# A change to a kernel

A Trainium2 kernel in Tile. Each change is traced through the code before it is run; then its result is given, and at the end why.

## The inputs

From the reference program:

~~~python
D_MODEL = 1024
BATCH = 1
SEQ = 256
DEPTH = 2
BLOCK = 128
NORM_EPS = 1e-6
SWA_WINDOW = 128
SWA_HEADS = 4
SWA_KV_HEADS = 2
SWA_HEAD_DIM = 64
CONV_WIDTH = 256
CONV_K = 3
MLA_HEADS = 4
MLA_Q_RANK = 256
MLA_KV_RANK = 128
MLA_NOPE_DIM = 64
MLA_ROPE_DIM = 32
MLA_V_DIM = 64
ROPE_THETA = 10000.0
SB_HEADS = 4
SB_HEAD_DIM = 64
GROUP_WIDTH = 256
N_GROUPS = 4
D_MIX = GROUP_WIDTH * N_GROUPS
A_Q = SWA_HEADS * SWA_HEAD_DIM
A_KV = SWA_KV_HEADS * SWA_HEAD_DIM
SB_W = SB_HEADS * SB_HEAD_DIM
IN_SIZES = (A_Q, A_KV, A_KV,
            CONV_WIDTH, CONV_WIDTH, CONV_WIDTH,
            MLA_Q_RANK, MLA_KV_RANK, MLA_ROPE_DIM,
            SB_W, SB_W, SB_W,
            D_MIX)
D_IN = int(sum(IN_SIZES))
SPLIT_IDX = [int(v) for v in np.cumsum(IN_SIZES)[:-1]]
N_META = 16
DN_HEADS = 4
DN_DK = 128
DN_DV = 128
DN_KEY = DN_HEADS * DN_DK
DN_VAL = DN_HEADS * DN_DV
CONV_W = 4
CHUNK = 64
SA_HEADS = 8
SA_DH = 64
SA_W = SA_HEADS * SA_DH
IDX_HEADS = 8
IDX_DH = 64
K_MAX = 256
def setup_inputs(seed=0):
    out = dict(first_inputs(seed))
    for name, value in second_inputs(seed + 1).items():
        if name != "x":
            out[name + "_2"] = value
    return out
def setup_inputs(seed=0):
    import zlib
    import numpy as np
    out = dict(_drawn_inputs(seed))
    spreads = {}
    factors = {'attn_sinks': 2.828,
     'conv_b': 4.582,
     'mla_q_norm': 2.947,
     'dn_norm_g_2': 8.0,
     'b_grp_2': 8.0,
     'b_rtr_2': 7.144}
    for name, (base, spread) in spreads.items():
        noise = np.random.default_rng([zlib.crc32(name.encode()), seed]).standard_normal(out[name].shape)
        drawn = base * np.exp(spread * noise) if base else spread * noise
        out[name] = __import__('jax').numpy.asarray(drawn.astype(out[name].dtype))
    for name, factor in factors.items():
        out[name] = (out[name] * factor).astype(out[name].dtype)
    return out
~~~

## The kernel

This version passes the check below. Parts that the changes do not touch are left out, as marked.

~~~python
import numpy as np
import concourse.bass as bass
import concourse.tile as tile
from concourse import mybir
F = mybir.dt.float32
FR = mybir.dt.float32r
BF = mybir.dt.bfloat16
I32 = mybir.dt.int32
AF = mybir.ActivationFunctionType
OP = mybir.AluOpType
AX = mybir.AxisListType
PSUM = bass.MemoryType.PSUM
NEG = -1.0e30
D = 1024
TM1 = 256
CAP = 64
MAIN = 64
EPS = 1e-6
WARM0 = 20
ASIDE = ({0: (), 1: (), 2: ()}, {1: (), 2: (1,)})
EARLY = (0, 0), (1, 1)
FIRSTW = 3
PIECE = 512
WARM2 = 24, 10, 10
WARM1 = 8
GORD = (1, 3, 2, 0)
SEQ = (1, "conv", 3, 2, 0)
# ... lines 28 to 39 left out
    same = (j // 64) == (i // 64)
# ... lines 41 to 66 left out
_C = _consts()
MASKS = ["lt", "causal_neg", "window_neg", "dn_a", "dn_l", "lev1", "lev2", "lev4", "lev8", "lev16", "lev32", "lev1t", "ident"]
FIRST = ["freq", "eps6", "one", "ident"]
# ... lines 70 to 73 left out
NFIRST = sum(_COFF[_k][1] for _k in FIRST)
CONST = np.concatenate([_C[_k] for _k in _COFF], 1)
CMASK = np.concatenate([_C[_k] for _k in MASKS], 1)
# ... lines 77 to 89 left out
TT = ((0, 16), (16, 144), (144, 272))
ALPHA = float((2.0 * 2) ** 0.25)
def _cols(w, idx):
    return w[:, idx].reshape(8, 128, len(idx)).transpose(1, 0, 2).reshape(128, -1)
# ... lines 94 to 142 left out
def host2(inp):
# ... lines 144 to 148 left out
    order = ["iq", "dk", "dq", "dv", "dz", "sk", "sq", "sv"]
# ... lines 150 to 169 left out
    out["w2e"] = f("w2").reshape(2, 32, 2, 128, 1024).transpose(0, 1, 3, 2, 4).reshape(2, 32, 128, 2048)
    return {k: np.ascontiguousarray(v) for k, v in out.items()}
class K:
    def __init__(self, tc, ins, outs):
        self.tc, self.nc, self.ins, self.outs = tc, tc.nc, ins, outs
        self.flip = 0
        self.ring = 4
        self.ring2 = 11
    def c(self, name):
        o, n = _COFF[name]
        return self.cst[:, o:o + n]
    def b(self, name):
        o = MASKS.index(name) * 128
        return self.mask[:, o:o + 128]
    def ps(self, tag="ps"):
        return self.pp.tile([128, 512], F, name=tag, tag=tag, bufs=4)
    def sb(self, pool):
        def make(shape, name, dt=F, tag=None, bufs=1):
            n = int(np.prod(shape[1:])) * (2 if dt == BF else 4) * bufs
            self.rec[tag or name] = max(n, self.rec.get(tag or name, 0))
            return pool.tile(shape, dt, name=name, tag=tag or name, bufs=bufs)
        self.rec = {}
        return make
    def evac(self, out, in_, eng=None):
        nc = self.nc
        if eng is None:
            self.flip ^= 1
            eng = "a" if self.flip else "v"
        if eng == "a":
            nc.scalar.copy(out, in_)
        else:
            nc.vector.tensor_copy(out, in_)
    def setup(self, ctx):
        nc, tc = self.nc, self.tc
        self.cp = ctx.enter_context(tc.tile_pool(name="const", bufs=1))
        self.wp = ctx.enter_context(tc.tile_pool(name="wring", bufs=1))
        self.rp = ctx.enter_context(tc.tile_pool(name="resid", bufs=1))
        x = [self.rp.tile([128, 1024], F, name=f"x{t}", tag=f"h{t + 1}") for t in range(2)]
        self.pp = ctx.enter_context(tc.tile_pool(name="psum", bufs=4, space=PSUM))
        self.cst = self.cp.tile([128, CONST.shape[1]], F, name="cst")
        self.pos_i = self.cp.tile([128, 2], I32, name="pos_i")
        self.vec1 = [self.cp.tile([128, V1N], F, name=f"vec1_{l}") for l in range(2)]
        self.vec2 = [self.cp.tile([128, V2N], F, name=f"vec2_{l}") for l in range(2)]
# ... lines 213 to 218 left out
        self.h0 = self.rp.tile([128, 1024], F, name="h0", tag="h0")
        self.junk = self.cp.tile([128, 512], BF, name="junk")
        self.ident = self.c("ident")
        self.mask = self.cp.tile([128, CMASK.shape[1]], BF, name="mask")
        self.identb, self.causb, self.windb = self.b("ident"), self.b("causal_neg"), self.b("window_neg")
        self.onesb = self.cp.tile([128, 128], BF, name="onesb")
        nc.vector.memset(self.onesb, 1.0)
        self.zerob = self.cp.tile([128, 128], BF, name="zerob")
        nc.vector.memset(self.zerob, 0.0)
        self.mhalf = self.cp.tile([128, 8], F, name="mhalf")
        nc.vector.memset(self.mhalf, -0.5)
        return x
    def warm(self, n):
        p = self.ps().rearrange("p (i c) -> p i c", i=4)
        for i in range(n):
            m = self.nc.tensor.matmul(p, self.zerob, self.zerob[:, None, :].to_broadcast([128, 4, 128]), start=True, stop=True)
            self.tc.keep_in_program_order(m)
    def late(self, raw):
        nc = self.nc
        nc.sync.dma_start(self.cst[:, NFIRST:], self.ins["cst"][:, NFIRST:])
        nc.sync.dma_start(self.vec1[1], self.ins["vec1"][1])
        nc.sync.dma_start(self.h0[:16], self.ins["meta"])
        for l in range(2):
            nc.sync.dma_start(self.vec2[l], self.ins["vec2"][l])
        nc.sync.dma_start(raw, self.ins["cmask"])
        nc.vector.tensor_copy(self.mask, raw)
    def wtile(self, src, cols, k=8):
        w = self.wp.tile([128, 2048], F, name="w", tag="w", bufs=self.ring)
        self.nc.sync.dma_start(w[:, :k * cols], src)
        return w[:, :k * cols].rearrange("p (k c) -> p k c", k=k)
    def wsplit(self, sb, src, cols, k=8, tags=None, aside=0):
        nc = self.nc
        n = k * cols
        w = self.wp.tile([128, 2048], F, name="w", tag="w", bufs=self.ring)
# ... lines 253 to 267 left out
        return v(hi), v(lo)
    def act_set(self, name):
        return self.tc.keep_in_program_order(self.nc.scalar.preload_act_table_set(name)).ins
    def rsqrt(self, out, in_, scale, eps, mul=1.0):
        nc = self.nc
        nc.scalar.activation(out, in_, AF.Ln, bias=self.c(eps)[:in_.shape[0]], scale=scale)
        nc.scalar.activation(out, out, AF.Exp, scale=-0.5)
    def rope_tables1(self, tmp):
        nc = self.nc
        self.cs1 = self.cp.tile([128, 2, 2, 16], F, name="cs1")
# ... lines 278 to 300 left out
    def block1(self, x):
        with self.tc.tile_pool(name="act1", bufs=1, reuse_waits="tile") as ap:
# ... lines 303 to 320 left out
    def sums1(self, sb, x, t):
        ss = sb([128, 2], "ss", bufs=2)
        for hf in range(2):
            self.nc.scalar.activation(sb([128, 512], "junkx", BF, tag="bc"), x[t][:, hf * 512:(hf + 1) * 512], AF.Square,
                                      accum_out=ss[:, hf:hf + 1])
        return ss
    def rs1(self, sb, ss, n=128, eps=EPS):
        nc = self.nc
        b = sb([128, 1], "rsb", bufs=3)[:n]
        nc.vector.tensor_scalar(b, ss[:n, 0:1], 1.0 / D, eps, op0=OP.mult, op1=OP.add)
        rs = sb([128, 1], "rs", bufs=3)[:n]
        nc.scalar.activation(rs, ss[:n, 1:2], AF.Ln, bias=b, scale=1.0 / D)
        nc.scalar.activation(rs, rs, AF.Exp, scale=-0.5)
        return rs
    def scale1(self, sb, x, t, first=False):
        ss = self.sums1(sb, x, t)
        if first:
            rs = sb([128, 1], "rs", bufs=3)
            self.nc.gpsimd.tensor_add(rs, ss[:, 0:1], ss[:, 1:2])
            self.rpow(rs, rs, 1.0 / D, EPS)
        else:
            rs = self.rs1(sb, ss)
        hn = sb([128, 1024], "hn", tag="k4", bufs=4)
        for q in range(2):
            c = slice(q * 512, (q + 1) * 512)
            self.nc.vector.tensor_scalar(hn[:, c], x[t][:, c], rs, None, op0=OP.mult)
        return hn
    def pre1(self, sb, l, t, hn):
# ... lines 349 to 363 left out
    def layer1(self, l, x, sb):
# ... lines 365 to 368 left out
        V = lambda k, i=0: vec[:, V1OFF[k] + i:V1OFF[k] + i + 1]
# ... lines 370 to 390 left out
        def fm(u, half, p=None):
            w = unit(u)
            p = self.ps("mm")[:, :256] if p is None else p
            c = slice(half * 128, half * 128 + 128)
            for j, (a, b) in enumerate(((w[0], hh), (w[0], hl), (w[1], hh))):
                for k in range(8):
                    nc.tensor.matmul(p, a[:, k, c], b[:, k], start=j == 0 and k == 0, stop=j == 2 and k == 7)
            return p
        def tm(u, t, n):
            w = unit(u)
            p = self.ps("mm")[:, :n]
            s = slice(t * 128, (t + 1) * 128)
            for j, (a, b) in enumerate(((hh, w[0]), (hl, w[0]), (hh, w[1]))):
                for k in range(8):
                    nc.tensor.matmul(p, a[:, k, s], b[:, k], start=j == 0 and k == 0, stop=j == 2 and k == 7)
            return p
# ... lines 407 to 450 left out
        def gate(g):
            p = self.ps("mm")
            for i in range(2):
                fm(9 + g, i, p[:, i * 256:(i + 1) * 256])
                if i:
                    self.silu(sg[:, 2 * g:2 * g + 2].rearrange("p i q -> p (i q)"), p, sb([128, 512], "ge"))
                yield
            here.add(("g", g))
# ... lines 459 to 475 left out
        yh, yl = sb([128, 8, 256], "yh", FR), sb([128, 8, 256], "yl", FR)
# ... lines 477 to 491 left out
        def wait(*names):
            while not all(n in here for n in names):
                yield
# ... lines 495 to 515 left out
        def softmax(t, ps, scale, sinks):
            P = (k4("P1") if t else k2("P0")).rearrange("p (h k) -> p h k", h=4)
# ... lines 518 to 520 left out
            nm = sb([128, 4], "nm", bufs=4)
# ... lines 522 to 566 left out
        def attend():
# ... lines 568 to 603 left out
            for i in range(2):
                H = slice(i, 4, 2)
# ... lines 606 to 642 left out
            for hp in range(2):
                H = slice(2 * hp, 2 * hp + 2)
# ... lines 645 to 672 left out
            def c_terms(h):
                r = slice(64 * (h % 2), 64 * (h % 2) + 64)
                return [(qn[r, h // 2], kn[r, h // 2]), (qr[r, h // 2], kr[r])]
# ... lines 676 to 695 left out
            def a_terms(h):
                r = slice(64 * (h // 2), 64 * (h // 2) + 64)
                return [(aq[r, h % 2], ak[r])]
# ... lines 699 to 706 left out
        def norms():
            for g in GORD:
                yield from wait(g, ("g", g))
                finish(g)
                yield
# ... lines 712 to 718 left out
        gm = self.wp.tile([128, 2048], F, name="gm", tag="w", bufs=self.ring) if l else None
# ... lines 720 to 723 left out
        acc = {}
        def out(t, us, groups):
            for g in groups:
                for u in us:
                    hf = u // 2
                    if (t, hf) not in acc:
                        acc[t, hf] = self.ps("mm")
                    o = acc[t, hf][:, (u % 2) * 256:(u % 2 + 1) * 256]
                    w = unit(f"o{u}")
                    s = slice(t * 128, (t + 1) * 128)
                    for j, (a, b) in enumerate(((yh, w[0]), (yl, w[0]), (yh, w[1]))):
                        for k in (2 * g, 2 * g + 1):
                            nc.tensor.matmul(o, a[:, k, s], b[:, k], start=u % 2 == 0 and (g, j, k) == (GORD[0], 0, 2 * g),
                                             stop=u % 2 == 1 and (g, j, k) == (GORD[-1], 2, 2 * g + 1))
        def sums(t, hf, ss):
            p = acc[t, hf]
            nc.scalar.activation(self.junk, p, AF.Square, accum_out=ss[:, hf:hf + 1])
            nc.vector.tensor_mul(mx[t][:, hf * 512:(hf + 1) * 512], p, gpost[:, hf * 512:(hf + 1) * 512])
        def add(t, ss):
            rs = self.rs1(small, ss)
            for hf in range(2):
                c = slice(hf * 512, (hf + 1) * 512)
                nc.vector.scalar_tensor_tensor(x[t][:, c], mx[t][:, c], rs, x[t][:, c], op0=OP.mult, op1=OP.add)
        small = self.small if l else sb
        ssq = [small([128, 2], "ssq", bufs=2) for _ in range(2)]
        for us, groups in (((0, 1), GORD[:2]), ((2, 3), GORD[:2]), ((0, 1), GORD[2:3]), ((2, 3), GORD[2:3]),
                           ((0, 1), GORD[3:]), ((2, 3), GORD[3:])):
# ... lines 751 to 765 left out
        def post():
            sums(1, 0, ssq[1])
            add(1, ssq[1])
        return post
    def silu(self, out, p, e):
        nc = self.nc
        nc.scalar.activation(e, p, AF.Exp, scale=-1.0)
        nc.scalar.activation(e, e, AF.Ln, bias=self.c("one")[:e.shape[0]])
        nc.scalar.activation(e, e, AF.Exp, scale=-1.0)
        nc.vector.tensor_mul(out, e, p)
    def rpow(self, out, in_, scale, eps):
        nc = self.nc
        n = in_.shape[0]
        nc.gpsimd.tensor_scalar(out, in_, scale, eps, op0=OP.mult, op1=OP.add)
        nc.gpsimd.tensor_tensor(out, out, self.mhalf[:n, :in_.shape[1]], op=OP.pow)
    def rows(self, dst, l, name):
        src = self.ins["rows2"]
        off = src.offset + (l * 4 + ROWS2.index(name)) * 1024
        self.nc.scalar.dma_start(dst, bass.AP(tensor=src.tensor, offset=off, ap=[[0, 128], [512, 2], [1, 512]]))
        return [dst[:, 0], dst[:, 1]]
    def turned(self, h, tiles):
        res = {}
        for t in tiles:
            n = TT[t][1] - TT[t][0]
            for q in range(2):
                p = res[t, q] = self.ps()
                for c in range(4):
                    self.nc.tensor.transpose(p[:, c * 128:c * 128 + n], h[t][:n, (4 * q + c) * 128:(4 * q + c + 1) * 128],
                                             self.ident[:n, :n])
        return res
    def transposed(self, dst, h, tiles, lo=None, eng=None, got=None):
        nc = self.nc
        for (t, q), p in (got or self.turned(h, tiles)).items():
            a, b = TT[t]
            v = p.rearrange("p (c n) -> p c n", c=4)[:, :, :b - a]
            o = dst[:, 4 * q:4 * q + 4, a:b]
            if lo is None:
                self.evac(o, v, eng)
            else:
                nc.scalar.copy(o, v)
                nc.vector.tensor_sub(lo[:, 4 * q:4 * q + 4, a:b], v, o.bitcast(F))
    def spreads(self, u, s, n, load=False):
        nc = self.nc
        nm, q = s[:n, 2:3], s[:, 3:5]
        nc.vector.tensor_scalar(nm, s[:n, 0:1], s[:n, 1:2], -1.0 / D, op0=OP.add, op1=OP.mult)
        for hf in range(2):
            nc.scalar.activation(self.junk[:n], u[hf][:n], AF.Square, bias=nm, accum_out=q[:n, hf:hf + 1])
        return nm, self.rs1(self.small, q, n, 1e-5)
    def layernorm(self, items, g, b):
        nc = self.nc
        todo = []
        for out, u, s, n, (nm, rs), aside in items:
            v, o = [x[:n] for x in u], [out[:n, hf * 512:(hf + 1) * 512] for hf in range(2)]
            for hf in aside:
                nb = s[:n, 5:6]
                nc.gpsimd.tensor_mul(nb, nm, rs)
                nc.scalar.activation(v[hf], v[hf], AF.Identity, bias=nb, scale=rs)
                nc.gpsimd.tensor_mul(v[hf], v[hf], g[hf][:n])
                nc.gpsimd.tensor_add(o[hf], v[hf], b[hf][:n])
            todo.append((v, o, n, nm, rs, aside))
        for v, o, n, nm, rs, aside in todo:
            for hf in range(2):
                if hf not in aside:
                    nc.vector.scalar_tensor_tensor(v[hf], v[hf], nm, g[hf][:n], op0=OP.add, op1=OP.mult)
            for hf in range(2):
                if hf not in aside:
                    nc.vector.scalar_tensor_tensor(o[hf], v[hf], rs, b[hf][:n], op0=OP.mult, op1=OP.add)
    def block2(self, l, h):
        from contextlib import ExitStack
        last = l == 1
        with ExitStack() as ctx:
            ap = ctx.enter_context(self.tc.tile_pool(name=f"act2_{l}", bufs=1, reuse_waits="tile"))
            h1 = self.attn2(l, h, ap, last)
        with ExitStack() as ctx:
            ap = ctx.enter_context(self.tc.tile_pool(name=f"moe_{l}", bufs=1, reuse_waits="tile"))
            post = self.moe(l, h1, ap, last)
        post()
        return h1
    def attn2(self, l, h, ap, last):
        nc = self.nc
        sb = self.sb(ap)
        for tag, w, bufs in (("d2", 512, 16), ("d2m", 64, 10), ("s272", 275, 12), ("P", 432, 2), ("PT", 384, 2), ("sv", 1536, 1),
                             ("bias1", 136, 1), ("bias2", 136, 1), ("ki", 272, 1), ("misc", 272, 1), ("sml", 48, 1), ("ex", 36, 1),
                             ("m8", 8, 4), ("whi0", 2048, 1), ("wlo0", 2048, 1), ("hh", 2176, 1),
                             ("yh", 1088, 1), ("oh", 1088, 1), ("ol", 1088, 1), ("qi", 1088, 1), ("whi1", 2048, 1),
                             ("wlo1", 2048, 1), ("hl", 2176, 1), ("zo", 2176, 1), ("skq", 2176, 1), ("qkv", 3264, 1)):
            sb([128, w], tag, bufs=bufs)
        vec = self.vec2[l]
        V = lambda k, i=0, n=1: vec[:, V2OFF[k] + i:V2OFF[k] + i + n]
        self.lg = self.cp.tile([128, 3, 36], F, name="lg", tag="lg", bufs=1)
# ... lines 856 to 879 left out
        def proj(p, name, i):
            w = unit(name, i // 2)
            c = slice((i % 2) * 128, (i % 2) * 128 + (80 if name == "misc" else 128))
            for j, (a, x) in enumerate(((w[0], hh), (w[0], hl), (w[1], hh))):
                for k in range(8):
                    nc.tensor.matmul(p, a[:, k, c], x[:, k], start=j == 0 and k == 0, stop=j == 2 and k == 7)
        def fm(name, i):
            p = self.ps("mm")[:, :272]
            proj(p, name, i)
            return p
# ... lines 890 to 916 left out
        nc.scalar.activation(ga, ga, AF.Exp, scale=-1.0)
# ... lines 918 to 923 left out
        def decays():
            p = self.ps()
            for i, m in enumerate(("tri_in", "blk", "top", "bot")):
                w = self.c(m) if i < 2 else self.c(m).to_broadcast([128, 128])
                if i < 2:
                    nc.tensor.matmul(p[:16, 4 * i:4 * i + 4], w[:16, :16], gg[:16, 0], start=True, stop=True)
                nc.tensor.matmul(p[:, 8 + 8 * i:16 + 8 * i], w, gg[:, 1:3].rearrange("p t h -> p (t h)"), start=True, stop=True)
            nc.vector.tensor_copy(gc[:16, 0].rearrange("p a h -> p (a h)"), p[:16, 0:8])
            nc.vector.tensor_copy(gc[:, 1:3], p[:, 8:24].rearrange("p (a t h) -> p t a h", a=2, t=2))
            nc.scalar.activation(egl, p[:, 24:40].rearrange("p (c t h) -> p t c h", c=2, t=2), AF.Exp)
# ... lines 934 to 938 left out
        def squares(i):
            c = (4, 5, 6, 7, 0, 1, 2, 3)[i]
            sq = s272("sqk")
            nc.scalar.activation(sq, qkv[:, c], AF.Square)
            nc.tensor.matmul(pss[:8, :272], self.c("pick")[:, 7 - c:15 - c], sq, start=i == 0, stop=i == 7)
# ... lines 944 to 969 left out
        q0 = 16 if last else 0
        nq = 272 - q0
        def delta():
# ... lines 973 to 999 left out
            def tile_(t):
# ... lines 1001 to 1012 left out
                E = l4("dE")
# ... lines 1014 to 1016 left out
                DA, DL = l4("DA"), l4("DL")
# ... lines 1018 to 1026 left out
                AT, LT = DA, DL
# ... lines 1028 to 1032 left out
                X, XT = l4("dX"), l4("dXT")
# ... lines 1034 to 1044 left out
                while s <= top:
# ... lines 1046 to 1048 left out
                    M = l4("dM")
                    nc.vector.tensor_mul(M[:n, :, :n], hv(pm, n)[:n], bc(f"lev{s}"))
                    yield
                    if s < top:
# ... lines 1053 to 1057 left out
                        X = X2
# ... lines 1059 to 1063 left out
                    XT = XT2
# ... lines 1065 to 1095 left out
            S = None
            for t, (a, b) in enumerate(TT):
# ... lines 1098 to 1103 left out
                for c in range(2 if t else 1):
# ... lines 1105 to 1114 left out
                    if not (t == 2 and c == 1):
# ... lines 1116 to 1125 left out
                        S = S2
# ... lines 1127 to 1144 left out
        yh = big("yh", "yh", FR)
        oh, ol = big("oh", "oh", FR), big("ol", "ol", FR)
        def select():
            rcos, rsin = self.c("rcos"), self.c("rsin")
            def rope(dst, p):
                raw = s272("raw")
                self.evac(raw, p, "a")
                q = self.ps("mm")
                nc.tensor.matmul(q[:, :272], self.c("swap"), raw, start=True, stop=True)
                t = s272("rt")
                nc.vector.tensor_mul(t, q[:, :272], rsin)
                nc.gpsimd.tensor_mul(raw, raw, rcos)
                nc.vector.tensor_add(dst, raw, t)
# ... lines 1158 to 1223 left out
            OFF = {0: 416, 1: 0, 2: 144}
            def probs(hd):
                hp, r = hd // 2, slice(64 * (hd % 2), 64 * (hd % 2) + 64)
                P = sb([128, 432], "P", bufs=2)
# ... lines 1228 to 1244 left out
            P = probs(0)
            for hd in range(8):
# ... lines 1247 to 1260 left out
                PT = sb([128, 384], "PT", bufs=2)
                PM = s272("PM", 16)
# ... lines 1263 to 1271 left out
                P = nxt
            self.yl = yl
        order = (1, 2) if last else (1, 2, 0)
        acc = {}
        def out(hf, t, parts):
            a, b = TT[t]
            n = b - a
            p = acc[hf, t]
            for part in parts:
                hi, lo = (yh, self.yl) if part else (oh, ol)
                for g in range(2):
                    w = unit("wo", 2 * hf + g)
                    for j, (x, ww) in enumerate(((hi, 0), (lo, 0), (hi, 1))):
                        for k in range(4):
                            nc.tensor.matmul(p[:n, g * 256:(g + 1) * 256], x[:, k, a:b], w[ww][:, 4 * part + k],
                                             start=part == 0 and g == 0 and j == 0 and k == 0,
                                             stop=part == 1 and g == 1 and j == 2 and k == 3)
                        yield
        def early():
            for t in order:
                acc[0, t] = self.ps()
                yield from out(0, t, (0,))
# ... lines 1294 to 1296 left out
        first = run[0]
# ... lines 1298 to 1312 left out
        g1, b1 = self.rows(gb[:, 0:2], l, "ln1_g_2"), self.rows(gb[:, 2:4], l, "ln1_b_2")
# ... lines 1314 to 1316 left out
        def logits(t):
            a, b = TT[t]
            self.transposed(hT, h, [t], eng="a")
            yield
            p = self.ps()
            for k in range(8):
                nc.tensor.matmul(p[:b - a, :36], hT[:, k, a:b], wr[:, k], start=k == 0, stop=k == 7)
            nc.vector.tensor_add(self.lg[:b - a, t], p[:b - a, :36], V("brt", 0, 36)[:b - a])
            yield
        turn = {t: logits(t) for t in order}
        us = {t: sb([128, 6], "lnu_s", bufs=3) for t in order}
        for hf in range(2):
            for t in order:
                n = TT[t][1] - TT[t][0]
                if hf:
                    acc[hf, t] = self.ps("mm")
                for i, _ in enumerate(out(hf, t, (0, 1) if hf else (1,))):
                    if hf and t == 0 and i == 2:
                        next(turn[1])
                p = acc[hf, t]
                c = slice(hf * 512, (hf + 1) * 512)
                nc.vector.scalar_tensor_tensor(u[t][hf][:n], h[t][:n, c], ALPHA, p[:n], op0=OP.mult, op1=OP.add,
                                               accum_out=us[t][:n, hf:hf + 1])
                if hf:
                    self.layernorm([(h[t], u[t], us[t], n, self.spreads(u[t], us[t], n), ())], g1, b1)
        for t in order:
            for _ in turn[t]:
                pass
        return h
    def moe(self, l, h, ap, last):
        nc = self.nc
        sb = self.sb(ap)
        tiles = (1, 2) if last else (0, 1, 2)
        T = len(tiles)
        q0 = 16 if last else 0
        nr = self.ring2
        seq = [0]
        def wunit(src, cols, k):
            u = seq[0]
            seq[0] += 1
            u -= FIRSTW
            if u >= 0 and u % (nr + self.ring) < nr:
                w = sb([128, 2048], f"w2r{u % (nr + self.ring)}")
            else:
                w = self.wp.tile([128, 2048], F, name="w", tag="w", bufs=self.ring)
            self.tc.keep_in_program_order(nc.sync.dma_start(w, src))
            return w.rearrange("p (k c) -> p k c", k=k)
        for i in range(nr):
            sb([128, 2048], f"w2r{i}")
        lg = self.lg[:, 3 - T:]
        part = {}
# ... lines 1368 to 1380 left out
        S = lambda nm, n=None, dt=F: sb([128, T] + ([n] if n else []), nm, dt)
        wide = lambda x, n: x[:, :, None].to_broadcast([128, T, n])
        def first_max(x, n, m, at, hot):
            nc.vector.tensor_reduce(m, x, axis=AX.X, op=OP.max)
            c = S(f"rcand{n}", n)
            nc.vector.tensor_tensor(c, x, m[:, :, None].to_broadcast([128, T, n]), op=OP.is_equal)
            nc.vector.scalar_tensor_tensor(c, c, -64.0, iota(n), op0=OP.mult, op1=OP.add)
            nc.vector.tensor_reduce(at, c, axis=AX.X, op=OP.min)
            nc.vector.tensor_tensor(hot, c, at[:, :, None].to_broadcast([128, T, n]), op=OP.is_equal)
# ... lines 1390 to 1397 left out
        mk, at = S("rmk", 2), S("rat", 2)
# ... lines 1399 to 1433 left out
        nc.vector.scalar_tensor_tensor(code, wide(ga, 2), 8.0, at, op0=OP.mult, op1=OP.add)
        nc.vector.tensor_scalar(code, code, 512.0, 64.0 * 9 * 512 - 1, op0=OP.mult, op1=OP.add)
        rk = S("rrk", 32)
        nc.vector.scalar_tensor_tensor(rk, P4[:, :T], 1.0, sel, op0=OP.add, op1=OP.mult)
        rkm = {t: rk[:, j] for j, t in enumerate(tiles)}
        if not last:
            r2 = sb([48, 32], "rrk2")
            nc.vector.tensor_copy(r2, rk[:48, 0])
            nc.vector.tensor_copy(r2[32:48], rk[:16, 0])
            rkm[0] = r2
        rows = {0: 48, 1: 128, 2: 128}
        order = [t for t in (1, 2, 0) if t in tiles]
        def onehot(g):
            OH = {}
            for t in order:
                n = rows[t]
                OH[t] = sb([n, 4, CAP], f"OH{t}", FR, bufs=2)
                nc.vector.tensor_tensor(OH[t], self.c("i64")[:n, None, :].to_broadcast([n, 4, CAP]),
                                        rkm[t][:n, 4 * g:4 * g + 4, None].to_broadcast([n, 4, CAP]), op=OP.is_equal)
            return OH
        OH0 = onehot(0)
        self.count(sb, P4[:, T])
# ... lines 1456 to 1460 left out
        R = sb([128, 4, 272], "rowsR")
        def spread():
            for r in range(4):
                p = self.ps()
                for j, t in enumerate(tiles):
                    a, b = TT[t]
                    n = b - a
                    src = (code if r < 2 else gate)[:n, j, r % 2:r % 2 + 1]
                    nc.tensor.matmul(p[:, a:b], src.to_broadcast([n, 128]), self.ident[:n, :n], start=j == 0, stop=j == T - 1)
                self.evac(R[:, r, q0:], p[:, q0:272])
        acc = h
        pend = []
        fresh = [True]
        sums = {t: self.small([128, 6], "lns", bufs=3) for t in tiles}
        spread2 = {}
        halves = lambda x: [x[:, :512], x[:, 512:]]
        def flush(final=False):
            for t in order:
                a, b = TT[t]
                n = b - a
                for hf in range(2):
                    p = self.ps()
                    for j, (ot, ys) in enumerate(pend):
                        for m in range(2):
                            nc.tensor.matmul(p, ot[:, a:a + 128], ys[hf][m], start=j == 0 and m == 0,
                                             stop=j == len(pend) - 1 and m == 1)
                    c = slice(hf * 512, (hf + 1) * 512)
                    if fresh[0]:
                        nc.vector.scalar_tensor_tensor(acc[t][:n, c], h[t][:n, c], ALPHA, p[:n], op0=OP.mult, op1=OP.add)
                    else:
                        nc.vector.scalar_tensor_tensor(acc[t][:n, c], acc[t][:n, c], 1.0, p[:n], op0=OP.mult, op1=OP.add,
                                                       accum_out=sums[t][:n, hf:hf + 1])
                if final:
                    spread2[t] = self.spreads(halves(acc[t]), sums[t], n)
            fresh[0] = False
            pend.clear()
        def load13(i):
            return [[wunit(self.ins["w13"][l, 2 * i + s, :, q * 2048:(q + 1) * 2048], 512, 4) for q in range(2)]
                    for s in range(2)]
        def load2(i):
            return [wunit(self.ins["w2e"][l, 2 * i + s], 1024, 2) for s in range(2)]
        for g in range(8):
            OH = onehot(g) if g else OH0
            passes = [(x, OH[t]) for t in order for x in part[t]]
            xg = sb([128, 8, 4 * CAP], "xg", bufs=2)
            for k in range(0, 8, 2):
                p = self.ps()
                for kk in range(2):
                    for i, (x, o) in enumerate(passes):
                        nc.tensor.matmul(p[:, kk * 256:(kk + 1) * 256], x[:, (k + kk) * 128:(k + kk + 1) * 128],
                                         o.rearrange("p e c -> p (e c)"), start=i == 0, stop=i == len(passes) - 1)
                self.evac(xg[:, k:k + 2].rearrange("p k c -> p (k c)"), p)
            def first(pr, hook=None):
                i = 2 * g + pr
                w13 = load13(i)
                ph = self.ps("mm")
                for k in range(8):
                    if k == 4 and hook:
                        hook()
                    for s in range(2):
                        nc.tensor.matmul(ph[64 * s:64 * s + 64], xg[:, k, (2 * pr + s) * CAP:(2 * pr + s + 1) * CAP],
                                         w13[s][k // 4][:, k % 4], start=k == 0, stop=k == 7)
                ident = self.c("slot")[:, i:i + 1]
                ot = sb([128, 272], "ot", FR, bufs=3)
                o1 = sb([128, 272], "o1", bufs=2)
                gs = sb([128, 2], "gs", bufs=2)
                for k in range(2):
                    nc.vector.scalar_tensor_tensor(o1[:, q0:], R[:, k, q0:], ident, R[:, 2 + k, q0:], op0=OP.is_equal,
                                                   op1=OP.mult, accum_out=gs[:, k:k + 1])
                nc.vector.tensor_add(gs[:, 0:1], gs[:, 0:1], gs[:, 1:2])
                nc.vector.tensor_scalar(o1[:, q0:], R[:, 0, q0:], ident, None, op0=OP.is_equal)
                nc.vector.scalar_tensor_tensor(ot[:, q0:272], R[:, 1, q0:], ident, o1[:, q0:], op0=OP.is_equal, op1=OP.add)
                hid = sb([128, 256], "hid", bufs=2)
                nc.scalar.activation(hid, ph[:, :256], AF.Silu)
                nc.vector.scalar_tensor_tensor(hid, hid, gs[:, 0:1], ph[:, 256:], op0=OP.mult, op1=OP.mult)
                return ot, hid
            def turn(hid):
                p = self.ps()
                for f in range(2):
                    nc.tensor.transpose(p[:, f * 128:(f + 1) * 128], hid[:, f * 128:(f + 1) * 128], self.ident)
                hidT = sb([128, 2, 128], "hidT", bufs=2)
                self.evac(hidT.rearrange("p f c -> p (f c)"), p[:, :256], "a")
                return hidT
            def second(pr, ot, hidT, hook=None):
                w2 = load2(2 * g + pr)
                ys = []
                for hf in range(2):
                    if hf and hook:
                        hook()
                    p = self.ps("mm")
                    for f in range(2):
                        for s in range(2):
                            nc.tensor.matmul(p[64 * s:64 * s + 64], hidT[:, f, 64 * s:64 * s + 64],
                                             w2[s][:, f, hf * 512:(hf + 1) * 512], start=f == 0, stop=f == 1)
                    yh = sb([128, 512], "yh", FR, bufs=4)
                    yl = sb([128, 512], "yl", FR, bufs=4)
                    nc.scalar.copy(yh, p)
                    nc.vector.tensor_sub(yl, p, yh.bitcast(F))
                    ys.append((yh, yl))
                pend.append((ot, ys))
            if g == 7:
                self.overflow(l, tiles, sb, rkm, rows, R, part, acc, q0, sums)
            turned = []
            o0, h0 = first(0, spread if g == 0 else None)
            o1, h1 = first(1, lambda: turned.append(turn(h0)))
            second(0, o0, turned[0], lambda: turned.append(turn(h1)))
            if g == 7:
                flush()
            second(1, o1, turned[1])
            if g == 7:
                self.act_set("natural_log_exp_and_others")
                gb = self.wp.tile([128, 2, 1024], F, name="gb", tag="w", bufs=self.ring)
                src = self.ins["rows2"]
                for i in range(2):
                    off = src.offset + (l * 4 + 2 + i) * 1024
                    nc.sync.dma_start(gb[:, i], bass.AP(tensor=src.tensor, offset=off, ap=[[0, 128], [1, 1024]]))
            flush(g == 7)
        def post():
            self.layernorm([(acc[t], halves(acc[t]), sums[t], TT[t][1] - TT[t][0], spread2[t], ASIDE[l][t]) for t in order],
                           halves(gb[:, 0]), halves(gb[:, 1]))
        return post
    def count(self, sb, lengths):
        nc = self.nc
        mxc = sb([128, 1], "mxc")
        nc.vector.tensor_reduce(mxc, lengths, axis=AX.X, op=OP.max)
        self.rounds = (272 - MAIN + CAP - 1) // CAP
        cmp = sb([128, 5], "cmp")
        for r in range(self.rounds):
            nc.vector.tensor_scalar(cmp[:, r:r + 1], mxc, float(MAIN + CAP * r), None, op0=OP.is_gt)
        nr = sb([128, 1], "nr")
        nc.vector.tensor_reduce(nr, cmp[:, :self.rounds], axis=AX.X, op=OP.add)
        self.nri = sb([128, 1], "nri", I32)
        nc.vector.tensor_copy(self.nri, nr)
    def overflow(self, l, tiles, sb, rkm, rows, R, part, acc, q0, sums):
# ... lines 1595 to 1600 left out
        with tc.For_i(0, nrv, 1):
            nc.vector.tensor_scalar(base, base, float(CAP), None, op0=OP.add)
            nc.vector.memset(ef, -1.0)
            with tc.For_i(0, 32, 1) as e:
                w13 = []
                for q in range(2):
                    w = self.wp.tile([128, 2048], F, name="w", tag="w", bufs=self.ring)
                    nc.sync.dma_start(w, self.ins["w13"][l, bass.ds(e, 1), :, q * 2048:(q + 1) * 2048].rearrange("o p c -> p (o c)"))
                    w13.append(w.rearrange("p (k c) -> p k c", k=4))
                nc.vector.tensor_scalar(ef, ef, 1.0, None, op0=OP.add)
                oe = sb([128, 32], "oe")
                nc.vector.tensor_scalar(oe, self.c("i32"), ef, None, op0=OP.is_equal)
                xg = sb([128, 8, CAP], "oxg", tag="yh", bufs=4)
                OH = {}
                for t in tiles:
                    n = rows[t]
                    re = sb([128, 1], "ore", bufs=2)
                    scr = sb([128, 32], "oscr", bufs=2)
                    nc.vector.scalar_tensor_tensor(scr[:n], rkm[t][:n], 1.0, oe[:n], op0=OP.mult, op1=OP.mult, accum_out=re[:n])
                    nc.vector.tensor_sub(re[:n], re[:n], base[:n])
                    OH[t] = sb([n, 4, CAP], f"OH{t}", FR, bufs=2)[:, 0]
                    nc.vector.tensor_scalar(OH[t], self.c("s64")[:n], re[:n], None, op0=OP.is_equal)
                passes = [(x, OH[t]) for t in tiles for x in part[t]]
                for k in range(8):
                    p = self.ps()
                    for i, (x, o) in enumerate(passes):
                        nc.tensor.matmul(p[:, :CAP], x[:, k * 128:(k + 1) * 128], o, start=i == 0, stop=i == len(passes) - 1)
                    self.evac(xg[:, k], p[:, :CAP])
                ident = sb([128, 1], "oid")
                nc.vector.scalar_tensor_tensor(ident, ef, 512.0, base, op0=OP.mult, op1=OP.add)
                nc.vector.tensor_add(ident, ident, self.c("col"))
                ot = sb([128, 272], "ot", FR, bufs=3)
                o1 = sb([128, 272], "o1", bufs=2)
                gs = sb([128, 2], "gs", bufs=2)
                for k in range(2):
                    nc.vector.scalar_tensor_tensor(o1[:64, q0:], R[:64, k, q0:], ident[:64], R[:64, 2 + k, q0:],
                                                   op0=OP.is_equal, op1=OP.mult, accum_out=gs[:64, k:k + 1])
                nc.vector.tensor_add(gs[:64, 0:1], gs[:64, 0:1], gs[:64, 1:2])
                nc.vector.tensor_scalar(o1[:64, q0:], R[:64, 0, q0:], ident[:64], None, op0=OP.is_equal)
                nc.vector.scalar_tensor_tensor(ot[:64, q0:272], R[:64, 1, q0:], ident[:64], o1[:64, q0:], op0=OP.is_equal,
                                               op1=OP.add)
                ph = self.ps("mm")
                for k in range(8):
                    nc.tensor.matmul(ph[:64], xg[:, k], w13[k // 4][:, k % 4], start=k == 0, stop=k == 7)
                hid = sb([128, 256], "hid", bufs=2)
                w = self.wp.tile([128, 2048], F, name="w", tag="w", bufs=self.ring)
# ... lines 1647 to 1655 left out
                for hf in range(2):
# ... lines 1657 to 1659 left out
                    yh = sb([128, 512], "yh", FR, bufs=4)[:64]
# ... lines 1661 to 1663 left out
                    for t in tiles:
# ... lines 1665 to 1670 left out
                        nc.vector.scalar_tensor_tensor(acc[t][:n, c], acc[t][:n, c], 1.0, p2[:n], op0=OP.mult, op1=OP.add,
                                                       accum_out=sums[t][:n, hf:hf + 1])
def program(tc, ins, out):
    from contextlib import ExitStack
    nc = tc.nc
    with ExitStack() as ctx:
        k = K(tc, ins, None)
        x = k.setup(ctx)
        x = k.block1(x)
        h = [k.h0, *x]
        for l in range(2):
            h = k.block2(l, h)
        for t in range(2):
            nc.sync.dma_start(out[t], h[t + 1])
def kernel(**inputs):
    import concourse.bacc as bacc
    from concourse.bass_utils import run_bass_kernel_spmd
    arrays = {**host1(inputs), **host2(inputs)}
    nc = bacc.Bacc("TRN2", target_bir_lowering=False, num_devices=1, dynamic_dma_scratch_size=1024)
    ins = {n: nc.dram_tensor(n, a.shape, mybir.dt.from_np(a.dtype), kind="ExternalInput").ap() for n, a in arrays.items()}
    out = nc.dram_tensor("out", (2, 128, D), F, kind="ExternalOutput").ap()
    with tile.TileContext(nc) as tc:
        program(tc, ins, out)
    r = run_bass_kernel_spmd(nc, [arrays], core_ids=[0])
    return r.results[0]["out"].reshape(1, 256, D)
~~~

## The check

Each version is built for the chip and then run in the instruction-level simulator with its race detector on. The run must end, and the outputs must be finite and agree with the reference within bounds. A version can fail by a data race, a semaphore race, a deadlock, NaN or inf, wrong values, a read of memory that it has not written, or a refusal by the build. The simulator fills memory that was never written with NaN and refuses most reads of bytes that still belong to an earlier tile. Tile gives a tile its slot at its first write; tiles of one tag take their slots in the order in which the code first writes them, while other ready work may be reordered; a deadlock over slots is found when the kernel is built.

## Change 1, to the kernel above

~~~diff
--- before.py
+++ after.py
@@ -19,6 +19,7 @@
 WARM0 = 20
 ASIDE = ({0: (), 1: (), 2: ()}, {1: (), 2: (1,)})
 EARLY = (0, 0), (1, 1)
+RING2 = 12, 13
 FIRSTW = 3
 PIECE = 512
 WARM2 = 24, 10, 10
@@ -174,7 +175,6 @@
         self.tc, self.nc, self.ins, self.outs = tc, tc.nc, ins, outs
         self.flip = 0
         self.ring = 4
-        self.ring2 = 11
     def c(self, name):
         o, n = _COFF[name]
         return self.cst[:, o:o + n]
@@ -1349,7 +1349,7 @@
         tiles = (1, 2) if last else (0, 1, 2)
         T = len(tiles)
         q0 = 16 if last else 0
-        nr = self.ring2
+        nr = RING2[l]
         seq = [0]
         def wunit(src, cols, k):
             u = seq[0]
@@ -1447,7 +1447,7 @@
             OH = {}
             for t in order:
                 n = rows[t]
-                OH[t] = sb([n, 4, CAP], f"OH{t}", FR, bufs=2)
+                OH[t] = sb([n, 4, CAP], f"OH{t}", FR)
                 nc.vector.tensor_tensor(OH[t], self.c("i64")[:n, None, :].to_broadcast([n, 4, CAP]),
                                         rkm[t][:n, 4 * g:4 * g + 4, None].to_broadcast([n, 4, CAP]), op=OP.is_equal)
             return OH
@@ -1502,7 +1502,7 @@
         for g in range(8):
             OH = onehot(g) if g else OH0
             passes = [(x, OH[t]) for t in order for x in part[t]]
-            xg = sb([128, 8, 4 * CAP], "xg", bufs=2)
+            xg = sb([128, 8, 4 * CAP], "xg")
             for k in range(0, 8, 2):
                 p = self.ps()
                 for kk in range(2):
@@ -1521,8 +1521,8 @@
                         nc.tensor.matmul(ph[64 * s:64 * s + 64], xg[:, k, (2 * pr + s) * CAP:(2 * pr + s + 1) * CAP],
                                          w13[s][k // 4][:, k % 4], start=k == 0, stop=k == 7)
                 ident = self.c("slot")[:, i:i + 1]
-                ot = sb([128, 272], "ot", FR, bufs=3)
-                o1 = sb([128, 272], "o1", bufs=2)
+                ot = sb([128, 272], "ot", FR, bufs=2)
+                o1 = sb([128, 272], "o1")
                 gs = sb([128, 2], "gs", bufs=2)
                 for k in range(2):
                     nc.vector.scalar_tensor_tensor(o1[:, q0:], R[:, k, q0:], ident, R[:, 2 + k, q0:], op0=OP.is_equal,
@@ -1558,8 +1558,6 @@
                     nc.vector.tensor_sub(yl, p, yh.bitcast(F))
                     ys.append((yh, yl))
                 pend.append((ot, ys))
-            if g == 7:
-                self.overflow(l, tiles, sb, rkm, rows, R, part, acc, q0, sums)
             turned = []
             o0, h0 = first(0, spread if g == 0 else None)
             o1, h1 = first(1, lambda: turned.append(turn(h0)))
@@ -1574,6 +1572,8 @@
                 for i in range(2):
                     off = src.offset + (l * 4 + 2 + i) * 1024
                     nc.sync.dma_start(gb[:, i], bass.AP(tensor=src.tensor, offset=off, ap=[[0, 128], [1, 1024]]))
+            if g == 7:
+                self.overflow(l, tiles, sb, rkm, rows, R, part, acc, q0, sums)
             flush(g == 7)
         def post():
             self.layernorm([(acc[t], halves(acc[t]), sums[t], TT[t][1] - TT[t][0], spread2[t], ASIDE[l][t]) for t in order],
@@ -1618,7 +1618,7 @@
                     scr = sb([128, 32], "oscr", bufs=2)
                     nc.vector.scalar_tensor_tensor(scr[:n], rkm[t][:n], 1.0, oe[:n], op0=OP.mult, op1=OP.mult, accum_out=re[:n])
                     nc.vector.tensor_sub(re[:n], re[:n], base[:n])
-                    OH[t] = sb([n, 4, CAP], f"OH{t}", FR, bufs=2)[:, 0]
+                    OH[t] = sb([n, 4, CAP], f"OH{t}", FR)[:, 0]
                     nc.vector.tensor_scalar(OH[t], self.c("s64")[:n], re[:n], None, op0=OP.is_equal)
                 passes = [(x, OH[t]) for t in tiles for x in part[t]]
                 for k in range(8):
@@ -1629,8 +1629,8 @@
                 ident = sb([128, 1], "oid")
                 nc.vector.scalar_tensor_tensor(ident, ef, 512.0, base, op0=OP.mult, op1=OP.add)
                 nc.vector.tensor_add(ident, ident, self.c("col"))
-                ot = sb([128, 272], "ot", FR, bufs=3)
-                o1 = sb([128, 272], "o1", bufs=2)
+                ot = sb([128, 272], "ot", FR, bufs=2)
+                o1 = sb([128, 272], "o1")
                 gs = sb([128, 2], "gs", bufs=2)
                 for k in range(2):
                     nc.vector.scalar_tensor_tensor(o1[:64, q0:], R[:64, k, q0:], ident[:64], R[:64, 2 + k, q0:],
~~~

### Trace

1. The hunks, in order:
 - `RING2 = 12, 13` is added at module level.
 - `self.ring2 = 11` is removed.
 - `nr = RING2[l]` sets the count of tags `w2r{i}`, 8192 bytes each per partition.
 - `OH{t}` in `onehot` goes from two slots to one.
 - `xg` goes from two slots to one.
 - `ot` goes from three to two, and `o1` from two to one.
 - The call to `self.overflow` moves from before `first(0, ...)` of g = 7 to after the `gb` loads, before `flush(True)`.
 - In `overflow`, `OH{t}`, `ot` and `o1` get the same new counts.

2. Names. `RING2` is read as `RING2[l]` with l of 0 or 1, so both entries exist. The printed reader of `self.ring2` was `nr = self.ring2`, now replaced. `wunit` closes over `nr`, and `for i in range(nr)` still declares every tag.

3. Space, layer 0, bytes per partition.
 - Each `OH{t}` is 4·64·4 = 1024, and three tags save 3072. `xg` is 8·256·4 = 8192 and saves 8192. `ot` and `o1` are 272·4 = 1088 each and save 2176. The saving is 13440.
 - One more `w2r` costs 8192. The pool shrinks by 5248.

4. Space, layer 1.
 - `tiles` is (1, 2), so no `OH0` exists; the saving is 2048 + 8192 + 2176 = 12416 minus nothing else, against two more `w2r` at 16384. The net growth is 3968.
 - The unchanged layer 0 pool, with 11 rings, fitted under the same outer pools. Layer 1 before the change was smaller by 2048 for `OH0`, by 128 for `rrk2`, by the shorter `S` tiles, and by whatever `part[0]` takes. Each `x` in `part[t]` is sliced to column 1024, which is 4096 bytes if float32.
 - One such tile for t = 0 plus `OH0` exceeds 3968. The allocation lines of `part` are left out, so the total cannot be formed, but the printed shapes point to room.

5. Weight ring. There are 12 units per g and 96 in all; u runs from -3 to 92.
 - Layer 0, modulus 16: u = -3..-1 use `w`, 0..11 use `w2r0..11`, 12..15 use `w`. u = 16 returns to `w2r0`, last read by matmuls traced earlier. Near the end 76..79 use `w`, 80..91 use `w2r`, and 92 uses `w`.
 - Layer 1, modulus 17: 13..16 use `w`, 17 returns to `w2r0`, 81..84 use `w`, and 92 uses `w2r7`.
 - Could a load wait on a reader behind it? Each load is traced immediately before its use, and `keep_in_program_order` keeps that order. Each reused slot's readers are traced earlier, so none can.

6. Single `OH{t}`. `OH0` is written before the loop; `onehot(1)` is traced after the gathers of g = 0, which are its only readers. The vector write for g waits for PE gathers of g-1, and of the `OH` tiles those need only that of g-1. No cycle appears.

7. Single `xg`. The first evacuation of g overwrites the tile that `first(0)` and `first(1)` of g-1 read. Those matmuls come earlier in PE order, and the gathers of g can occupy the four `ps` slots while waiting without holding those matmuls back. The wait drains.

8. Two `ot`, one `o1`.
 - At g = 0, `first(0)` takes one `ot`, `first(1)` the other. Both stay in `pend` until `flush` reads `ot[:, a:a + 128]`. At g = 1 the third `ot` is first written after that flush is traced.
 - `o1` is last read by the write of `ot` on the same vector engine, before the next `first` writes it. Tile supplies the waits.

9. The moved overflow: what is live across it? At g = 7, `flush()` after `second(0, ...)` clears the first entry. `second(1, ...)` appends one, holding one `ot`, two `yh` and two `yl`. These are read only in `flush(True)`, after the loops.
 - `ot`: the held one takes one of two slots, and the loop's single `ot` takes the slot freed by the earlier flush. It fits exactly.
 - `w`: `gb` holds one of four until `post`. The body takes two for `w13` and one more `w`, three in all. It fits exactly.

10. `yh`, four slots: two held, and the body takes `oxg` under `tag="yh"` and one `yh` for each of two `hf`, which is three tiles for two free slots. Does the third wait on the held pair, whose release lies after the loop?
 - `xg` has its last printed read at `nc.tensor.matmul(ph[:64], xg[:, k], ...)`. The `yh` tiles are made in the later `for hf` loop, from results that go through `hid`.
 - So `oxg` can release its slot before the second `yh`. Tile allots slots from a free pool, not by a fixed index, so the second `yh` can take that slot. A strict rotation would point at a held slot and deadlock, which leaves a residue of risk. The lines 1661 to 1663 are left out, so any `yl` count there is unseen; two would fit its two free slots.

11. Values. `fresh[0]` became False at g = 0, so `acc` is complete enough to be added to at both positions. The additions only change order. `sums[t]` is written by overflow and then rewritten by `flush(True)` from the completed `acc`, and `spreads` follows. `rkm`, `R` and `part` have no later writer printed inside g = 7, so overflow still reads them intact. Its single `OH{t}` follows the last gather that read the main one.

12. Activation table. `act_set("natural_log_exp_and_others")` now precedes overflow, whose activation on `hid` is in lines left out. If it is Silu, the set no longer matches. The Trainium skill on ScalarE says a missing function gives wrong results without a fault, but also that the build places a load before every activation needing one. After the loop `spreads` uses Square and Ln, to which the same placement applies. This costs time, not values.

13. PSUM. `flush()` and `second(1)` evacuate all their tiles before the loops, and `pend` holds only SBUF tiles, so all `ps` and `mm` slots can be freed for the body.

14. Forecast. No fault is certain. The riskiest new access is the second `yh` inside the overflow body while `pend` holds two slots. It is closed by the last read of `xg` in the `ph` matmuls together with allocation from a free pool. A build-time slot deadlock there is the first alternative, then layer 1 space. The version is expected to pass.

Verdict before the run: it passes the check (chance of passing: 75 in 100).

### Result

The version deadlocked.

~~~text
DeadlockException: Deadlock detected!
Tile oxg_8143 (needed by I-8110, BassTileLoopBlock from kernel.py::1601) is waiting for a slot of tag 'yh' of pool 'moe_0' (bufs=4); only 2 of that tag's slots are held (by yh_8083, yh_8092), but this control-flow block can't start until as many are free as its body uses.
If the tiles on a line above must be live at the same time, raise bufs= for their tag or give some of them another tag.
  line 1692, in kernel: with tile.TileContext(nc) as tc:
~~~

## Trying a fix

The message names tag `yh` of `moe_0`: four slots, two held by `yh_8083` and `yh_8092`, and a loop block that starts only when all the slots its body uses are free. At g = 7 the held pair comes from `second(1, ...)`; `pend` keeps it for `flush(True)`, traced after the loop. The body writes `oxg` under `tag="yh"` and a `yh` for each of two `hf`, so it likely counts three against two free. Step 10 had these counts, but relied on reuse inside the body, which the entry condition does not grant. Moving the `self.overflow` call set this off: before, `pend` was empty there. The body needs one fewer `yh`. Tag `xg` supplies it without new space: its 8192-byte slot is last read by `first(1, ...)`, before the loop, and `oxg` needs 2048.

~~~diff
--- before.py
+++ after.py
@@ -1611,5 +1611,5 @@
                 oe = sb([128, 32], "oe")
                 nc.vector.tensor_scalar(oe, self.c("i32"), ef, None, op0=OP.is_equal)
-                xg = sb([128, 8, CAP], "oxg", tag="yh", bufs=4)
+                xg = sb([128, 8, CAP], "oxg", tag="xg")
                 OH = {}
                 for t in tiles:
~~~

The body then takes two `yh` for two free slots, and the one `xg` slot is free when the loop starts. No pool grows. The other printed tags fit exactly: one `ot` beside the held one, three `w` beside `gb`. A `yl` count in the left-out lines is likely two, which also fits. The remaining risks are a hidden tile there and the layer 1 space, whose total cannot be formed. A pass is likelier than not. Chance of passing: 80 in 100.

The patched version passed the check.

The patched version passed, so both layers' pools fit, closing the layer 1 space doubt; it was not run on a chip. The patch cures the fault for the check and keeps every part of the change. `oxg` now needs the one slot of tag `xg`, so the loop can start only once the g = 7 `xg` has been read for the last time. The `yl` count in the forecast was a guess at left-out lines. The run does not show how many overflow rounds were executed. The printed lines show no other place to mend.

## Why change 1 failed

The rule that decides the case comes from the message: the control-flow block "can't start until as many are free as its body uses". A slot given back midway in the body does not count. The held pair is released by the flush after the loop, and the loop waits for one of that pair's slots, which is the cycle.

In the passing kernel the same `oxg` line was safe because `pend.clear()` in the flush of g = 6 came before the overflow.

On a chip. The build stops while the instructions are being ordered, so no program exists and nothing reaches a chip.

The trace in hindsight. Step 10 is the wrong step. It counted correctly, "three tiles for two free slots", then closed the suspicion with "Tile allots slots from a free pool, not by a fixed index, so the second `yh` can take that slot". That assumed that slots are handed out tile by tile inside the loop, and put the remaining risk in a strict rotation.

Step 14 then called this place closed, though it named the deadlock as first alternative. Step 9's counts for `ot` and `w` fit under the block rule as well, and the patched version built with them. The layer 1 space doubt of steps 4 and 14 is settled by the same run. The ring arithmetic of step 5 recounts correctly.

To carry over. When a control-flow block stands where tiles written before it and not used in its body wait to be read after it, add, tag by tag, the slots these tiles hold across it to the slots its body uses, and compare the sum with `bufs`, since the block needs its slots free before it starts; a release inside the body does not count toward that start.
